# A change to a kernel

A Trainium2 kernel in raw Bass. Each change is traced through the code before it is run; then its result is given, and at the end why.

## The inputs

From the reference program:

~~~python
D_MODEL = 1024
BATCH = 1
SEQ = 1024
DEPTH = 2
DEC_BATCH = 8
DEC_SEQ = 16
PAST_LEN = 1024
CHUNK = 64
N_A = DEPTH // 2
N_B = DEPTH - N_A
HGRN_EXPAND = 128
A_WIDTH = D_MODEL
A_HEADS = A_WIDTH // HGRN_EXPAND
A_DK = HGRN_EXPAND
A_DV = A_WIDTH // A_HEADS
B_HEADS = 16
Q_LORA = 512
KV_LORA = 256
NOPE_DIM = 128
ROPE_DIM = 64
B_DV = 128
B_WIDTH = B_HEADS * B_DV
Q_BLOCK = 128
ROPE_BASE = 10000.0
EPS = 1e-6
NEG_INF = -1e30
ATTN_SCALE = (NOPE_DIM + ROPE_DIM) ** -0.5
ALPHA = (2 * DEPTH) ** 0.25
BETA = (8 * DEPTH) ** -0.25
kernel_name = 'hybrid_hgrn2_mla_yoco_stream_step'
_drawn_inputs = setup_inputs
def setup_inputs(seed: int = 0) -> dict:
    key = jax.random.key(seed)
    ks = jax.random.split(key, 20)
    nrm = lambda k, shp, s: jax.random.normal(k, shp, jnp.float32) * s
    return {
        'x_prompt': nrm(ks[0], (BATCH, SEQ, D_MODEL), 1.0),
        'x_sample': nrm(ks[1], (DEC_BATCH, DEC_SEQ, D_MODEL), 1.0),
        'state_hgrn': nrm(ks[2], (N_A, DEC_BATCH, A_HEADS, A_DK, A_DV), 0.5),
        'cache_ckv': nrm(ks[3], (DEC_BATCH, PAST_LEN, KV_LORA), 1.0),
        'cache_krope': nrm(ks[4], (DEC_BATCH, PAST_LEN, ROPE_DIM), 1.0),
        'w_in_a': nrm(ks[5], (N_A, D_MODEL, 4 * A_WIDTH), D_MODEL ** -0.5),
        'lb_gamma': nrm(ks[6], (N_A + 1, A_WIDTH), 0.1),
        'a_norm_g': 1.0 + nrm(ks[7], (N_A, A_DV), 0.02),
        'w_out_a': nrm(ks[8], (N_A, A_WIDTH, D_MODEL), BETA * A_WIDTH ** -0.5),
        'w_dkv': nrm(ks[9], (D_MODEL, KV_LORA + ROPE_DIM), D_MODEL ** -0.5),
        'kv_norm_g': 1.0 + nrm(ks[10], (KV_LORA,), 0.02),
        'w_uk': nrm(ks[11], (KV_LORA, B_HEADS, NOPE_DIM), KV_LORA ** -0.5),
        'w_uv': nrm(ks[12], (KV_LORA, B_HEADS, B_DV), KV_LORA ** -0.5),
        'w_in_b': nrm(ks[13], (N_B, D_MODEL, Q_LORA + B_WIDTH), D_MODEL ** -0.5),
        'q_norm_g': 1.0 + nrm(ks[14], (N_B, Q_LORA), 0.02),
        'w_uq': nrm(ks[15], (N_B, Q_LORA, B_HEADS * (NOPE_DIM + ROPE_DIM)), Q_LORA ** -0.5),
        'w_out_b': nrm(ks[16], (N_B, B_WIDTH, D_MODEL), BETA * B_WIDTH ** -0.5),
        'ln_g': 1.0 + nrm(ks[17], (DEPTH, D_MODEL), 0.02),
        'ln_b': nrm(ks[18], (DEPTH, D_MODEL), 0.02),
    }
def setup_inputs(seed=0):
    import zlib
    import numpy as np
    out = dict(_drawn_inputs(seed))
    spreads = {}
    factors = {'cache_ckv': 5.324,
     'cache_krope': 8.0,
     'a_norm_g': 8.0,
     'kv_norm_g': 2.73,
     'w_uk': 3.165,
     'q_norm_g': 8.0,
     'w_uq': 2.881}
    for name, (base, spread) in spreads.items():
        noise = np.random.default_rng([zlib.crc32(name.encode()), seed]).standard_normal(out[name].shape)
        drawn = base * np.exp(spread * noise) if base else spread * noise
        out[name] = jnp.asarray(drawn.astype(out[name].dtype))
    for name, factor in factors.items():
        out[name] = (out[name] * factor).astype(out[name].dtype)
    return out
~~~

## The kernel

This version passes the check below. Parts that the changes do not touch are left out, as marked.

~~~python
from contextlib import ExitStack
import numpy as np
import concourse.bass as bass
from concourse import mybir
F32 = mybir.dt.float32
F32R = mybir.dt.float32r
I32 = mybir.dt.int32
ACT = mybir.ActivationFunctionType
ALU = mybir.AluOpType
AX = mybir.AxisListType
P = 128
D = 1024
KD = D // P
SEQ, NSEQ, SLEN, PAST = 1024, 8, 16, 1024
T = SEQ + NSEQ * SLEN
NT = T // P
NPB = SEQ // P
TG = 384
NTG = T // TG
# ... lines 20 to 22 left out
HEADS, QL, KVL, RD, NOPE, DV = 16, 512, 256, 64, 128, 128
# ... lines 24 to 31 left out
def shape_constants():
# ... lines 33 to 44 left out
    half = RD // 2
    inv = np.power(f(10000.0), -np.arange(half, dtype=f) / f(half)).astype(f)
    ang = (pos[:, None] * inv[None, :]).astype(f)
    cos, sin = np.cos(ang).astype(f), np.sin(ang).astype(f)
    c["cos_nat"] = cos.reshape(NT, P, half).transpose(1, 0, 2).reshape(P, NT * half).copy()
    c["sin_nat"] = sin.reshape(NT, P, half).transpose(1, 0, 2).reshape(P, NT * half).copy()
# ... lines 51 to 79 left out
def round_high(nc, high, x):
    return nc.scalar.activation(high, x, ACT.Identity)
def round_low(nc, low, x, high):
    return nc.vector.tensor_tensor(low, x, high.bitcast(F32), ALU.subtract)
# ... lines 84 to 90 left out
def phase_mixer_a(nc, k, x_all):
# ... lines 92 to 94 left out
    with ExitStack() as ctx:
# ... lines 96 to 137 left out
        lb = m.sb("a_lb", [AH])
        oml = m.sb("a_oml", [AH])
        ang = m.sb("a_ang", [1])
        pj = m.ps("a_pj", [2, 3, BANK])
        gb = m.ps("a_gb", [2, BANK])
        x_loaded = [m.sem(f"a_x_loaded{i}") for i in range(3)]
        ident_loaded, x_turned, xh_done, xl_done = (m.sem("a_" + x) for x in ("ident_loaded", "x_turned", "xh_done", "xl_done"))
        w_loaded = [m.sem(f"a_w_loaded{i}") for i in range(2)]
        wh_ready, wl_ready, proj_done = m.sem("a_wh_ready"), m.sem("a_wl_ready"), m.sem("a_proj_done")
        const_loaded = m.sem("a_const_loaded")
        states_loaded, states_stored = m.sem("a_states_loaded"), m.sem("a_states_stored")
        final_stored, og_stored = m.sem("a_final_stored"), m.sem("a_og_stored")
        prep = m.sem("a_prep")
        zeroed = m.sem("a_zeroed")
        z_out, q_out, v_out, g_out = (m.sem(f"a_{x}_out") for x in "zqvg")
        g_step = m.sem("a_g_step")
        logf_done = m.sem("a_logf_done")
        key_done = m.sem("a_key_done")
        b_step = m.sem("a_b_step")
        gates = [m.sem(f"a_gate{i}") for i in range(4)]
        operand = [m.sem(f"a_operand{i}") for i in range(4)]
        pe_did = {s: m.sem(f"a_pe_{s}") for s in GLA_STEPS}
        out_of = {s: m.sem(f"a_out_{s}") for s in GLA_STEPS}
        spread_done = m.sem("a_spread")
        sq_done, ms_done, rs_step, on_ready = (m.sem("a_" + x) for x in
                                               ("sq_done", "ms_done", "rs_step", "on_ready"))
        state_step = m.sem("a_state_step")
        decay_done = m.sem("a_decay_done")
        early_done, late_done = m.sem("a_early_done"), m.sem("a_late_done")
        block = ctx.enter_context(nc.Block())
        x_banks = [gb[:, 0], gb[:, 1], pj[:, 1, 0], pj[:, 1, 1], pj[:, 1, 2]]
        def x_half(n):
            return slice(None), slice(4 * (n % 2), 4 * (n % 2) + 4), slice(n // 2 * P, n // 2 * P + P)
        def x_bank(n):
            return x_banks[n % len(x_banks)].rearrange("p (j q) -> p j q", j=4)
        def heads(eng, body):
            body(0, True, False)
            body(1, True, True)
            with eng.Fori(2, AH - 1) as h:
                body(h, True, True)
            body(AH - 1, True, True)
            body(AH, False, True)
        def step_out(eng, s, h):
            if s in ("S0", "S1"):
                eng.wait_ge(state_step, h * NPB + (4 * int(s[1]) + 4 - NPB))
            else:
                eng.wait_ge(out_of[s], h)
        def halves(x):
            b = x[:, 0:SEQ].rearrange("p (b c l) -> p b c l", c=2, l=CH)
            return b[:, :, 0], b[:, :, 1]
        def chunk_decay(c):
            d2 = decay[:, 0:NCH].rearrange("p (b c) -> p b c", c=2)
            return d2[:, :, c:c + 1].broadcast_to([P, NPB, CH])
        def chunks(x):
            return (x[:, 0:SEQ].rearrange("p (c l) -> p c l", l=CH),
                    x[:, SEQ:T].rearrange("p (c l) -> p c l", l=SLEN))
        @block.sync
        def _(sp):
            def load_w(h, c):
                if not (isinstance(h, int) and h == 0 and c < 2):
                    sp.wait_ge(w_loaded[c % 2], 16)
                    sp.wait_ge(wl_ready, h * 4 + (c - 1))
                sp.dma_start(w_raw[:, c % 2], w_in[:, :, bass.ds(h * P + COLUMN[c], P)]).then_inc(w_loaded[c % 2], 16)
            def body(h, proj, gla):
                if gla:
                    g = h - 1
                    if not (isinstance(h, int) and h == 1):
                        sp.wait_ge(states_stored, h * 16 - 16)
                    sp.dma_start(sts[:], d["state_hgrn"][0, :, bass.ds(g, 1)].rearrange("b o k v -> k (b o) v")).then_inc(states_loaded, 16)
                if proj:
                    load_w(h, 2)
                    load_w(h, 3)
                    if not (isinstance(h, int) and h == AH - 1):
                        load_w(h + 1, 0)
                        load_w(h + 1, 1)
                if gla:
                    g = h - 1
                    step_out(sp, "S1", h)
                    sp.dma_start(d["state_prompt"][0, 0, bass.ds(g, 1)].rearrange("o k v -> k (o v)"), st[:, 8]).then_inc(final_stored, 16)
                    sp.wait_ge(out_of["SS1"], h)
# ... lines 218 to 230 stand in the diff
            with nc.allow_non_contiguous_dma(reason="a few KB of vectors, once"):
                for row in range(2):
                    sp.dma_start(lbg[:, row, :], d["lb_gamma"][row].rearrange("(h p) -> p h", p=P)).then_inc(const_loaded, 16)
                sp.dma_start(ang[:], d["a_norm_g"].rearrange("o p -> p o")).then_inc(const_loaded, 16)
                for dst, src in loads:
                    sp.dma_start(dst[:], src).then_inc(const_loaded, 16)
            heads(sp, body)
            for s in (states_stored, final_stored, og_stored):
                sp.wait_ge(s, AH * 16)
        @block.tensor
        def _(pe):
            def tr(bank, slot, src):
                return nc.tensor.transpose(gb[:, bank, slot * P:(slot + 1) * P], src, k.ident[:])
            def blk(x, b):
                return x[:, b * P:(b + 1) * P]
            def step(i, h):
                s = GLA_STEPS[i]
                bank = i % 2
                if i >= 2:
                    step_out(pe, GLA_STEPS[i - 2], h)
                elif not (isinstance(h, int) and h == 1):
                    last = len(GLA_STEPS) - 1
                    pe.wait_ge(out_of[GLA_STEPS[last - (last - i) % 2]], h - 1)
                def out(slot, n=1):
                    return gb[:, bank, slot * P:(slot + n) * P]
                if s in ("V0", "V1"):
                    pe.wait_ge(v_out, h)
                    for j in range(4):
                        mm = tr(bank, j, blk(vt, 4 * int(s[1]) + j))
                elif s in ("K0", "K1"):
                    pe.wait_ge(operand[0], h)
                    for j in range(4):
                        mm = tr(bank, j, blk(kdec, 4 * int(s[1]) + j))
                elif s in ("C0", "C1"):
                    pe.wait_ge(operand[1], h)
                    pe.wait_ge(operand[2], h)
                    for j in range(4):
                        b = 4 * int(s[1]) + j
                        nc.tensor.matmul(out(j), blk(kin, b), blk(qin, b), start=True, stop=True)
                    pe.wait_ge(operand[0], h)
                    pe.wait_ge(operand[3], h)
                    for j in range(4):
                        b = 4 * int(s[1]) + j
                        mm = nc.tensor.matmul(gb[0:CH, bank, j * P + CH:(j + 1) * P], k_early[:, b], q_late[:, b], start=True, stop=True)
                elif s in ("S0", "S1"):
                    n = int(s[1])
                    pe.wait_ge(out_of[f"V{n}"], h)
                    pe.wait_ge(out_of[f"K{n}"], h)
                    for j in range(4):
                        mm = nc.tensor.matmul(out(j), kdn[:, j], vn[:, 4 * n + j], start=True, stop=True)
                elif s in ("O0", "O1"):
                    n = int(s[1])
                    pe.wait_ge(out_of[f"C{n}"], h)
                    step_out(pe, f"S{n}", h)
                    pe.wait_ge(operand[3], h)
                    for j in range(4):
                        b = 4 * n + j
                        mm = nc.tensor.matmul(out(j), sct[:, j], vn[:, b], start=True, stop=b == 0)
                        if b:
                            mm = nc.tensor.matmul(out(j), blk(qex, b), st[:, b], start=False, stop=True)
                elif s in ("OT0", "OT1", "SOT"):
                    n = ["OT0", "OT1", "SOT"].index(s)
                    pe.wait_ge(on_ready, h * 3 + (n - 2))
                    for j in range(4 if n < 2 else 1):
                        mm = tr(bank, j, on[:, j])
                elif s == "SI":
                    tr(bank, 0, blk(vt, NPB))
                    tr(bank, 1, blk(kdec, NPB))
                    mm = nc.tensor.matmul(out(2), blk(kin, NPB), blk(qin, NPB), start=True, stop=True)
                elif s == "SO":
                    pe.wait_ge(out_of["SI"], h)
                    pe.wait_ge(spread_done, h * 2)
                    pe.wait_ge(states_loaded, h * 16)
                    nc.tensor.matmul(out(0), sct8[:], vn[:, NPB], start=True, stop=False)
                    for i in range(NSEQ):
                        mm = nc.tensor.matmul(out(0), qdiag[:, i], sts[:, i], start=False, stop=i == NSEQ - 1)
                else:
# ... lines 308 to 315 stand in the diff
                    if n >= len(x_banks):
                        pe.wait_ge(xl_done, n - len(x_banks) + 1)
                    for j in range(4):
# ... lines 319 to 324 stand in the diff
                        step(i, h)
# ... lines 326 to 341 stand in the diff
                                         (k.act_h[:, kt, cols], k.act_l[:, kt, cols]),
                                         kt == 0, kt == KD - 1)
                            if kt == KD - 1 and tg == NTG - 1:
                                mm.then_inc(proj_done, 1)
                            if kt % 4 == 3:
                                if gla and 2 <= hook < 2 + len(GLA_STEPS):
                                    step(hook - 2, h)
                                hook += 1
            pe.wait_ge(ident_loaded, 16)
            heads(pe, body)
        @block.scalar
        def _(act):
            def high(h, c):
                act.wait_ge(w_loaded[c % 2], h * 32 + 16 * (c // 2 + 1))
                if not (isinstance(h, int) and h == 0 and c < 2):
                    act.wait_ge(proj_done, h * 4 + (c - 1))
                round_high(nc, w_h[:, c % 2], w_raw[:, c % 2]).then_inc(wh_ready, 1)
            def copy_o(s, n, h):
                act.wait_ge(pe_did[s], h)
                if not (isinstance(h, int) and h == 1 and n == 0):
# ... lines 362 to 373 stand in the diff
            def body(h, proj, gla):
                if proj and not (isinstance(h, int) and h == 0):
                    high(h, 1)
                if gla:
                    act.wait_ge(proj_done, h * 4)
                    if not (isinstance(h, int) and h == 1):
                        act.wait_ge(out_of["SOT"], h - 1)
                    nc.scalar.activation(sg[:].rearrange("p (a b) -> p a b", a=3), pj[:, 1, :, 0:TG], ACT.Sigmoid).then_inc(g_step, 1)
                    for n in range(2):
                        act.wait_ge(pe_did[f"V{n}"], h)
                        nc.scalar.copy(flat(vn[:, 4 * n:4 * n + 4]), gb[:, n]).then_inc(out_of[f"V{n}"], 1)
                if proj:
                    act.wait_ge(proj_done, h * 4 + 1)
                    if gla:
                        act.wait_ge(gates[2], h)
                    for dst, sign in ((fz, 1.0), (nz, -1.0)):
                        last = nc.scalar.activation(dst[:].rearrange("p (a b) -> p a b", a=3), pj[:, 0, :, 0:TG], ACT.Sigmoid, scale=sign)
                    last.then_inc(z_out, 1)
                    high(h, 2)
                if gla:
                    copy_o("O0", 0, h)
                if proj:
                    act.wait_ge(z_out, h + 1)
                    if isinstance(h, int):
                        a, b = oml[:, h:h + 1], lb[:, h:h + 1]
                    else:
                        a, b = oml[:, bass.ds(h, 1)], lb[:, bass.ds(h, 1)]
                    if isinstance(h, int) and h == 0:
                        act.wait_ge(prep, 7)
                    nc.scalar.activation(fz[:], fz[:], ACT.Ln, scale=a, bias=b).then_inc(logf_done, 1)
                    act.wait_ge(proj_done, h * 4 + 2)
                    if gla:
                        act.wait_ge(operand[2], h)
                        act.wait_ge(operand[3], h)
                    nc.scalar.copy(qq[:].rearrange("p (a b) -> p a b", a=3), pj[:, 1, :, 0:TG]).then_inc(q_out, 1)
                    high(h, 3)
                if gla:
                    copy_o("O1", 1, h)
                    copy_o("SO", 2, h)
                if proj:
                    act.wait_ge(proj_done, h * 4 + 3)
                    if gla:
                        act.wait_ge(pe_did["SI"], h)
                    nc.scalar.copy(vt[:].rearrange("p (a b) -> p a b", a=3), pj[:, 0, :, 0:TG]).then_inc(v_out, 1)
                    if not (isinstance(h, int) and h == AH - 1):
                        high(h + 1, 0)
                    act.wait_ge(b_step, h * 2 + 2)
                    for i, (dst, src, sc) in enumerate(((kdec, nz, 1.0), (kin, bm, -1.0), (qin, bm, 1.0), (qex, bb, 1.0))):
                        if gla:
                            act.wait_ge(pe_did["SO"], h)
                        nc.scalar.activation(dst[:], src[:], ACT.Exp, scale=sc).then_inc(gates[i], 1)
            heads(act, body)
        @block.gpsimd
        def _(pool):
            for x in (flat(sct[:]), sct8[:], flat(qdiag[:])):
                nc.gpsimd.memset(x, 0.0).then_inc(zeroed, 1)
            nc.gpsimd.memset(mhalf[:], -0.5).then_inc(zeroed, 1)
            nc.gpsimd.memset(eps[:], EPS).then_inc(zeroed, 1)
            pool.wait_ge(zeroed, 5)
            def body(h, proj, gla):
                if gla:
                    def norm(n):
                        w = 4 if n < 2 else 1
                        pool.wait_ge(ms_done, h * 3 + (n - 2))
                        nc.gpsimd.tensor_tensor(rs[:, 0:w], ms[:, 0:w], eps[:, 0:w], ALU.add).then_inc(rs_step, 1)
                        pool.wait_ge(rs_step, h * 6 + (2 * n - 5))
                        nc.gpsimd.tensor_tensor(rs[:, 0:w], rs[:, 0:w], mhalf[:, 0:w], ALU.pow).then_inc(rs_step, 1)
                    pool.wait_ge(zeroed, 5)
                    pool.wait_ge(operand[3], h)
                    q = qdiag[:]
                    diag = bass.AP(q.tensor, q.offset, [q.ap[0], [P + SLEN, NSEQ], [1, SLEN]])
                    nc.gpsimd.tensor_copy(diag, qex[:, SEQ:T].rearrange("p (a b) -> p a b", a=NSEQ)).then_inc(spread_done, 1)
                    norm(0)
                    pool.wait_ge(out_of["SI"], h)
                    v8 = vn[:, NPB:NPB + 1].broadcast_to([P, NSEQ, P])
                    nc.gpsimd.tensor_tensor(vexp[:], v8, member[:].rearrange("p (a o) -> p a o", o=1).broadcast_to([P, NSEQ, P]), ALU.mult).then_inc(spread_done, 1)
                    norm(1)
                    norm(2)
                if proj:
                    (k0, k1), (kk0, kk1) = halves(kdec), halves(kk)
                    pool.wait_ge(gates[0], h + 1)
                    nc.gpsimd.tensor_tensor(k_early[:], k0, kk0, ALU.mult).then_inc(early_done, 1)
                    nc.gpsimd.tensor_tensor(k1, k1, kk1, ALU.mult)
                    nc.gpsimd.tensor_tensor(kdec[:, SEQ:T], kdec[:, SEQ:T], kk[:, SEQ:T], ALU.mult)
                    pool.wait_ge(gates[1], h + 1)
                    nc.gpsimd.tensor_tensor(kin[:], kin[:], kk[:], ALU.mult).then_inc(operand[1], 1)
                    pool.wait_ge(early_done, h + 1)
                    pool.wait_ge(decay_done, h * 3 + 2)
                    nc.gpsimd.tensor_tensor(k0, k_early[:], chunk_decay(1), ALU.mult).then_inc(operand[0], 1)
            pool.wait_ge(const_loaded, 16 * 7)
            heads(pool, body)
        @block.vector
        def _(dve):
# ... lines 467 to 478 stand in the diff
            for row in range(2):
                nc.vector.tensor_tensor(lbg[:, row], lbg[:, row], lbs[:], ALU.subtract).then_inc(prep, 1)
            dve.wait_ge(prep, 4)
            nc.vector.tensor_tensor(lbs[:], lbe[:, 0], lbe[:, 1], ALU.add).then_inc(prep, 1)
            dve.wait_ge(prep, 5)
            nc.vector.reciprocal(lbs[:], lbs[:]).then_inc(prep, 1)
            dve.wait_ge(prep, 6)
            nc.vector.tensor_tensor(lb[:], lbe[:, 0], lbs[:], ALU.mult)
            nc.vector.tensor_tensor(oml[:], lbe[:, 1], lbs[:], ALU.mult).then_inc(prep, 1)
            dve.wait_ge(prep, 7)
            dve.wait_ge(zeroed, 5)
            def body(h, proj, gla):
                def bank(s):
                    return gb[:, GLA_STEPS.index(s) % 2]
                def keys(n):
                    dve.wait_ge(pe_did[f"K{n}"], h)
                    nc.vector.tensor_copy(flat(kdn[:]), bank(f"K{n}")).then_inc(out_of[f"K{n}"], 1)
                def scores(n):
                    dve.wait_ge(zeroed, 5)
                    dve.wait_ge(pe_did[f"C{n}"], h)
                    nc.vector.copy_predicated(flat(sct[:]), mask_p[:], bank(f"C{n}")).then_inc(out_of[f"C{n}"], 1)
                def states(n):
                    dve.wait_ge(pe_did[f"S{n}"], h)
                    if n == 0:
                        dve.wait_ge(operand[3], h)
                    if n == 1 and not (isinstance(h, int) and h == 1):
                        dve.wait_ge(final_stored, h * 16 - 16)
                    for j in range(4):
                        c = 4 * n + j
                        to = st[:, c + 1]
                        cs = bank(f"S{n}")[:, j * P:(j + 1) * P]
                        if c == 0:
                            last = nc.vector.tensor_copy(to, cs)
                        else:
                            dve.wait_ge(state_step, h * NPB + (c - NPB))
                            last = nc.vector.scalar_tensor_tensor(out=to, in0=st[:, c], scalar=decay_b[:, c:c + 1], in1=cs, op0=ALU.mult, op1=ALU.add)
                        last.then_inc(state_step, 1)
                def square(n):
                    w = 4 if n < 2 else 1
                    dve.wait_ge(out_of[("O0", "O1", "SO")[n]], h)
                    if n == 0:
                        if not (isinstance(h, int) and h == 1):
                            dve.wait_ge(pe_did["SOT"], h - 1)
                    else:
                        dve.wait_ge(pe_did[f"OT{n - 1}"], h)
                    nc.vector.scalar_tensor_tensor(out=on[:, 0:w], in0=osb[:, 0:w], scalar=1.0 / P, in1=osb[:, 0:w], op0=ALU.mult, op1=ALU.mult).then_inc(sq_done, 1)
                    dve.wait_ge(sq_done, h * 3 + (n - 2))
                    nc.vector.tensor_reduce(ms[:, 0:w], on[:, 0:w], AX.X, ALU.add).then_inc(ms_done, 1)
                def normed(n):
                    w = 4 if n < 2 else 1
                    dve.wait_ge(rs_step, h * 6 + (2 * n - 4))
                    nc.vector.tensor_tensor(on[:, 0:w], osb[:, 0:w], rs[:, 0:w].rearrange("p (a o) -> p a o", o=1).broadcast_to([P, w, P]), ALU.mult).then_inc(on_ready, 1)
                def gated(s, n):
                    dve.wait_ge(pe_did[s], h)
                    if n == 0 and not (isinstance(h, int) and h == 1):
                        dve.wait_ge(og_stored, h * 16 - 16)
                    w = 4 * P if n < 2 else P
                    cols = slice(4 * P * n, 4 * P * n + w)
                    nc.vector.scalar_tensor_tensor(out=og[:, cols], in0=bank(s)[:, 0:w], scalar=ang[:, 0:1], in1=sg[:, cols], op0=ALU.mult, op1=ALU.mult).then_inc(out_of[s], 1)
                def sample_states(n):
                    dve.wait_ge(pe_did[f"SS{n}"], h)
                    for j in range(4):
                        i = 4 * n + j
                        last = nc.vector.scalar_tensor_tensor(out=sts[:, i], in0=sts[:, i], scalar=decay[:, NCH + i:NCH + i + 1], in1=bank(f"SS{n}")[:, j * P:(j + 1) * P], op0=ALU.mult, op1=ALU.add)
                    last.then_inc(out_of[f"SS{n}"], 1)
                if proj and not (isinstance(h, int) and h == 0):
                    low(h, 1)
                if gla:
                    dve.wait_ge(g_step, h)
                    nc.vector.tensor_tensor(sg[:].rearrange("p (a b) -> p a b", a=3), pj[:, 1, :, 0:TG], sg[:].rearrange("p (a b) -> p a b", a=3), ALU.mult).then_inc(g_out, 1)
                    dve.wait_ge(gates[3], h)
                    keys(0)
                    scores(0)
                    states(0)
                if gla:
                    square(0)
                if proj:
                    low(h, 2)
                    dve.wait_ge(z_out, h + 1)
                    o1 = oml[:, h:h + 1] if isinstance(h, int) else oml[:, bass.ds(h, 1)]
# ... lines 559 to 572 left out
                if proj:
# ... lines 574 to 585 left out
                    low(h, 3)
# ... lines 587 to 595 left out
                if proj:
                    if not (isinstance(h, int) and h == AH - 1):
                        low(h + 1, 0)
# ... lines 599 to 654 left out
def middle_programs(nc, k, m, kept_at, heads):
    d = k.d
    nk = KD
    half = RD // 2
# ... lines 659 to 665 left out
    first = Arena(nc, (kept_at, kept_at + size))
# ... lines 667 to 678 left out
    cos = few.take("m_cos", [NT, half])
    sin = few.take("m_sin", [NT, half])
# ... lines 681 to 712 left out
    rt = late.take("m_rt", [2, 2, half])
# ... lines 714 to 722 left out
    def pc(i):
        return bank[:, 3 * (i % 2):3 * (i % 2) + 3, 0:TG]
# ... lines 725 to 846 left out
    def _(pe):
# ... lines 848 to 854 left out
        def body(t, par, ge1, ge2):
# ... lines 856 to 859 left out
            for kt in range(nk):
                if not ge1:
                    pe.wait_ge(first_low, kt // GP + 1)
                    pe.wait_ge(wl_ready, kt + 1)
                for h in range(2):
                    cols = slice(h * BANK, (h + 1) * BANK)
                    last = product(nc, py(par)[:, h], (g_h[:, par, kt], g_l[:, par, kt]),
                                   (w_h[:, kt, cols], w_l[:, kt, cols]), kt == 0, kt == nk - 1)
# ... lines 868 to 871 left out
        def columns(i, tg):
            cols = slice(tg * TG, (tg + 1) * TG)
            for kt in range(KD):
                mm = product(nc, pc(i)[:, tg], (c_h[:, i % 2, kt], c_l[:, i % 2, kt]),
                             (k.act_h[:, kt, cols], k.act_l[:, kt, cols]), kt == 0, kt == KD - 1)
            if tg == NTG - 1:
                mm.then_inc(c_done, 1)
        for i in range(2):
            pe.wait_ge(cl_ready, i + 1)
            pe.wait_ge(sum_done, NT - 1 + i)
            for tg in range(NTG - 1):
# ... lines 883 to 886 left out
        for i in range(2):
            columns(i, NTG - 1)
        def column_tile(i):
            pe.wait_ge(cl_ready, i + 1)
            columns_free(pe, i - 2)
            for tg in range(NTG):
# ... lines 893 to 897 left out
        def latent(t):
# ... lines 899 to 904 left out
            for kt in range(KD):
                cols = slice(t * P, (t + 1) * P)
                mm = product(nc, bank[:, 6 + t % 2, 0:KV], (k.act_h[:, kt, cols], k.act_l[:, kt, cols]),
                             (kvw_h[:, kt], kvw_l[:, kt]), kt == 0, kt == KD - 1)
# ... lines 909 to 1036 left out
    def _(dve):
# ... lines 1038 to 1110 left out
        def latent(t):
# ... lines 1112 to 1121 left out
            both = lambda a: a[:, t:t + 1].broadcast_to([P, 2, half])
# ... lines 1123 to 1125 left out
            for copy in range(2):
                nc.vector.tensor_tensor(krn[:, par, copy, 0:half], rt[:, 0, 0], rt[:, 1, 1], ALU.subtract)
                last = nc.vector.tensor_tensor(krn[:, par, copy, half:], rt[:, 1, 0], rt[:, 0, 1], ALU.add)
# ... lines 1129 to 1181 left out
def place_of(u):
    G, half = unit(u)
    e, g = ORDER[G]
    return e, 2 * g + half, g
# ... lines 1186 to 1205 left out
def heads_programs(nc, k, m, kept_at):
# ... lines 1207 to 1260 left out
    def rope_part(tg, i, n=1):
        at = (0, 3 * TG, PB * SEQ - 3 * TG)[tg] + i * TG
        return flat_p[:, at:at + n * TG]
# ... lines 1264 to 1270 left out
    def load_w(sp, pr, first):
        if not first:
            sp.wait_ge(S["wl_ready"], pr * WPARTS)
            sp.wait_ge(S["proj_done"], pr * NP + (STEP["UT"] + 1 - NP))
        for e in range(2):
            for at, col, w in ((e * NOPE, 0, NOPE), (2 * NOPE + e * RD, NOPE, RD)):
                sp.dma_start(uq(w_raw)[:, :, at:at + w], d["w_uq"][0].rearrange("(a p) e -> p a e", p=P)[:, :, bass.ds(pr * (2 * QD) + (e * QD + col), w)]).then_inc(S["uq_loaded"], 16)
        for dst, src in ((uk, "w_uk"), (uv, "w_uv")):
            sp.dma_start(dst(w_raw), d[src].rearrange("(a p) h n -> p a (h n)", p=P)[:, :, bass.ds(pr * GQ, GQ)]).then_inc(S["ukv_loaded"], 16)
    def load_first(sp):
        load_w(sp, 0, True)
# ... lines 1282 to 1285 left out
    def _(sp):
# ... lines 1287 to 1293 left out
        def body(pr, first, last):
            load_gate(pr, 0, first)
            load_gate(pr, 1, first)
            if not last:
                load_w(sp, pr + 1, False)
# ... lines 1299 to 1331 left out
    def _(pe):
        def W(v, a, c):
            return v(w_h)[:, a, c], v(w_l)[:, a, c]
        def proj(pr, s, first):
# ... lines 1336 to 1356 left out
            elif s[0] in "QR":
                tg = int(s[-1])
                cols = slice(tg * TG, tg * TG + TG)
                for a in range(4):
# ... lines 1361 to 1365 left out
                    mm = product(nc, bank[:, b, 0:TG], left, (k.cq_h[:, a, cols], k.cq_l[:, a, cols]), a == 0, a == 3)
# ... lines 1367 to 1465 left out
    def _(act):
        def proj(pr, s, first):
            i, b = STEP[s], bank[:, place(s, first)]
            if s[0] == "R":
# ... lines 1470 to 1473 left out
                if tg == 2:
                    if not first:
                        act.wait_ge(S["qr_stored"], pr * 16)
                    nc.scalar.copy(qr[0:RD], rope_sums(tg)[:, :, SEQ - 2 * TG:TG])
                nc.scalar.activation(rq[0:RD, :, tg * TG:tg * TG + TG], rope_sums(tg), ACT.Identity, scale=SCALE).then_inc(S["rq_high"], 1)
# ... lines 1479 to 1486 left out
            elif s[0] == "Q":
                e, tg = "AB".index(s[1]), int(s[2])
                if tg == 2:
                    nc.scalar.copy(qs[:, e], b[:, SEQ - 2 * TG:TG]).then_inc(S["qs_ready"], 1)
                nc.scalar.activation(qn_h[:, e, tg * TG:tg * TG + TG], b[:, 0:TG], ACT.Identity, scale=SCALE).then_inc(S["proj_high"], 1)
# ... lines 1492 to 1497 left out
        def shift(pr, tg, first):
            act.wait_ge(S["rope_cos"], pr * 3 + tg + 1)
            x = bank[:, place(f"R{tg}", first), 0:TG]
# ... lines 1501 to 1510 left out
        def turned(pr, u):
            for i, (uu, place, w) in enumerate(TSTEPS):
# ... lines 1513 to 1515 left out
                G, half = unit(u)
                if half == 0 and G >= 2 and place == 1:
                    act.wait_ge(S["pv_done"], pr * NG + G - 1)
                q = slice(half * P, half * P + P)
# ... lines 1520 to 1570 left out
    def _(dve):
        def cosines(pr, tg, first):
            dve.wait_ge(S["proj_done"], pr * NP + STEP[f"R{tg}"] + 1)
            x = bank[:, place(f"R{tg}", first), 0:TG]
            nc.vector.tensor_tensor(rope_part(tg, 0), x, cos[:, tg * TG:tg * TG + TG], ALU.mult).then_inc(S["rope_cos"], 1)
        def sines(pr, tg):
# ... lines 1577 to 1579 left out
            nc.vector.tensor_tensor(x, x, sin[:, tg * TG:tg * TG + TG], ALU.mult).then_inc(S["rope_sin"], 1)
# ... lines 1581 to 1586 left out
        def rope_low(pr, tg):
            dve.wait_ge(S["rq_high"], pr * 3 + tg + 1)
            c = slice(tg * TG, tg * TG + TG)
            scaled_low(rq[RD:P, :, c], rope_sums(tg), rq[0:RD, :, c]).then_inc(S["rq_out"], 1)
        def scaled_low(out, x, high):
            return nc.vector.scalar_tensor_tensor(out=out, in0=x, scalar=SCALE, in1=high.bitcast(F32), op0=ALU.mult, op1=ALU.subtract)
        def proj(pr, s, first):
# ... lines 1594 to 1597 left out
            elif s[0] == "Q":
                e, tg = "AB".index(s[1]), int(s[2])
                at = (slice(None), e, slice(tg * TG, tg * TG + TG))
                scaled_low(qn_l[at], b[:, 0:TG], qn_h[at]).then_inc(S["proj_out"], 1)
# ... lines 1602 to 1620 left out
        def turned(pr, u):
            for i, (uu, place, w) in enumerate(TSTEPS):
# ... lines 1623 to 1625 left out
                G, half = unit(u)
                at = (slice(None), slice(place, place + w), slice(half * P, half * P + P))
# ... lines 1628 to 1713 left out
def samples_programs(nc, k, m, kept_at, heads):
# ... lines 1715 to 1964 left out
    def _(act):
        def high(x, i, par):
            if isinstance(i, int) and i < NSEQ and x not in turns(i):
                return
            n, at = turn_number(i, x)
            j = int(x[1])
            if x[0] == "K":
                if j == 0 and not (isinstance(i, int) and i == 0):
                    act.wait_ge(S["s_done"], i * 2)
                return keys_high(act, j, n, at, 1 - par)
            b = bank[:, at]
            if j == 0 and not (isinstance(i, int) and i == 0):
                act.wait_ge(S["o_done"], i)
            act.wait_ge(S["t_done"], n + 1)
            if j < 4:
                o = round_high(nc, pt_h[:, 4 * (j % 2):4 * (j % 2) + 4, j // 2 * P:j // 2 * P + P], b.rearrange("p (a q) -> p a q", a=4))
            else:
                o = round_high(nc, pt_h[0:SLEN, KB], b[0:SLEN, 0:2 * P])
            o.then_inc(S["t_high"], 1)
# ... lines 1984 to 2006 left out
        def body(i, par, first, last):
            cache_high(i, par, 0)
            high("W1", i, par)
            cache_high(i, par, 1)
            for x in ("W4", "W2"):
                high(x, i, par)
            exp(i, 0)
            high("W3", i, par)
            normed(i, 0)
            for x in ("K0", "K1"):
                high(x, i, par)
            exp(i, 1)
            high("K2", i, par)
            normed(i, 1)
            for x in ("K3", "K4"):
                high(x, i, par)
            if not last:
                q_high(act, i + 1, 1 - par)
            high("K5", i, par)
            cache_high(i, par, 2)
            high("K6", i, par)
            if not first:
                result(i - 1)
            high("W0", i, par)
        seqs(act, body)
        for x in BEFORE:
            high(x, NSEQ, 0)
        k.output.first_high(act)
        result(NSEQ - 1)
    def scaled_low(out, x, high):
        return nc.vector.scalar_tensor_tensor(out=out, in0=x, scalar=SCALE, in1=high.bitcast(F32), op0=ALU.mult, op1=ALU.subtract)
# ... lines 2038 to 2065 left out
    def _(dve):
        def low(x, i, par):
            if isinstance(i, int) and i < NSEQ and x not in turns(i):
                return
            n, at = turn_number(i, x)
            j = int(x[1])
            if x[0] == "K":
                return keys_low(dve, j, n, at, 1 - par)
            b = bank[:, at]
            dve.wait_ge(S["t_high"], n + 1)
            if j < 4:
                to = (slice(None), slice(4 * (j % 2), 4 * (j % 2) + 4), slice(j // 2 * P, j // 2 * P + P))
                o = round_low(nc, pt_l[to], b.rearrange("p (a q) -> p a q", a=4), pt_h[to])
            else:
                o = round_low(nc, pt_l[0:SLEN, KB], b[0:SLEN, 0:2 * P], pt_h[0:SLEN, KB])
            o.then_inc(S["t_out"], 1)
# ... lines 2082 to 2095 left out
        def body(i, par, first, last):
            cache_low(i, par, 0)
            low("W1", i, par)
            cache_low(i, par, 1)
            low("W4", i, par)
            largest(i, 0)
            low("W2", i, par)
            inverted(i, 0)
            for x in ("W3", "K0"):
                low(x, i, par)
            largest(i, 1)
            low("K1", i, par)
            inverted(i, 1)
            for x in ("K2", "K3", "K4"):
                low(x, i, par)
            if not last:
                q_low(dve, i + 1, 1 - par)
            low("K5", i, par)
            cache_low(i, par, 2)
            for x in ("K6", "W0"):
                low(x, i, par)
        seqs(dve, body)
        for x in BEFORE:
            low(x, NSEQ, 0)
# ... lines 2120 to 2129 left out
def output_programs(nc, k, m, kept_at, middle, heads, samples):
# ... lines 2131 to 2139 left out
    first = Arena(nc, (kept_at, samples.kr_at), (heads.stage_at, heads.stage_at + 4 * STAGE))
# ... lines 2141 to 2232 left out
    def _(pe):
        def columns(t, kt):
            for h in range(2):
                cols = slice(h * BANK, (h + 1) * BANK)
                gh, gl, _ = g[kt // GP]
                wh, wl, _ = w[kt]
                mm = product(nc, py(t)[:, h], (gh[:, kt % GP, t % 3], gl[:, kt % GP, t % 3]), (wh[:, cols], wl[:, cols]), kt == 0, kt == nk - 1)
            if kt == nk - 1:
                mm.then_inc(y_done, 1)
            elif t == 0 and kt % GP == GP - 1:
                mm.then_inc(part_done, 1)
        for kt in range(nk):
            pe.wait_ge(first_low, F0 + kt // GP + 1)
            pe.wait_ge(wl_ready, W0 + kt + 1)
            for t in range(first_tiles):
                if kt == 0 and t == first_tiles - 1:
                    pe.wait_ge(samples.S["o_out"], NSEQ)
                columns(t, kt)
            if kt == 3:
                for j in range(4):
                    samples.project_values(pe, j)
        for t in range(first_tiles, NT):
# ... lines 2255 to 2257 left out
            for kt in range(nk):
                if t == first_tiles and kt % GP == 0:
                    pe.wait_ge(next_low, kt // GP + 1)
                    if kt == 0:
                        pe.wait_ge(samples.S["uv_out"], 4)
                columns(t, kt)
# ... lines 2264 to 2357 left out
def encoder(nc, d):
# ... lines 2359 to 2364 left out
    with nc.sbuf_tensor("ident", [P, P], F32) as k.ident:
        with ExitStack() as low:
# ... lines 2367 to 2423 left out
~~~

## The check

Each version is built for the chip and then run in the instruction-level simulator with its race detector on. The run must end, and the outputs must be finite and agree with the reference within bounds. A version can fail by a data race, a semaphore race, a deadlock, NaN or inf, wrong values, a read of memory that it has not written, or a refusal by the build. The simulator fills memory that was never written with NaN and refuses most reads of bytes that still belong to an earlier tile.

## Change 1, to the kernel above

~~~diff
--- before.py
+++ after.py
@@ -218,13 +218,14 @@
                     sp.dma_start(d["state_sample"][0, :, bass.ds(g, 1)].rearrange("b o k v -> k (b o) v"), sts[:]).then_inc(states_stored, 16)
                     sp.wait_ge(out_of["SOT"], h)
                     sp.dma_start(d["scratch_o"][bass.ds(g, 1)].rearrange("o p t -> p (o t)"), og[:]).then_inc(og_stored, 16)
-            load_w(0, 0)
             sp.dma_start(k.ident[:], d["ident"]).then_inc(ident_loaded, 16)
             for t in range(NT):
                 if t >= 3:
                     sp.wait_ge(x_turned, 2 * (t - 2))
                 sp.dma_start(xn[:, t % 3, :], x_all(t)).then_inc(x_loaded[t % 3], 16)
-                if t == 2:
+                if t == 1:
+                    load_w(0, 0)
+                if t == 5:
                     load_w(0, 1)
             loads = [(mask_p, d["mask_prompt"]), (mask_s, d["mask_sample"]), (restart, d["restart"]),
                      (member, d["member"])]
@@ -308,8 +309,8 @@
                     n = int(s[2])
                     mm = nc.tensor.matmul(out(0, 4), kd8[:], flat(vexp[:, 4 * n:4 * n + 4]), start=True, stop=True)
                 mm.then_inc(pe_did[s], 1)
-            def turn_x(tg):
-                for n in range(tg * 2 * TG // P, (tg + 1) * 2 * TG // P):
+            def turn_x(first, last):
+                for n in range(first, last):
                     t = n // 2
                     if n % 2 == 0:
                         pe.wait_ge(x_loaded[t % 3], 16 * (t // 3 + 1))
@@ -319,6 +320,12 @@
                         c = 4 * (n % 2) + j
                         last = nc.tensor.transpose(x_bank(n)[:, j], xn[:, t % 3, c * P:(c + 1) * P], k.ident[:])
                     last.then_inc(x_turned, 1)
+            XG = 2 * TG // P
+            def first_product(tg, kt):
+                half = tg * XG
+                pe.wait_ge(xl_done, half + (XG - 1 if kt < 4 else XG))
+                if tg < NTG - 1 and kt in (2, 4, 6):
+                    turn_x(half + XG + kt - 2, half + XG + kt)
             def body(h, proj, gla):
                 if not proj:
                     for i in range(len(GLA_STEPS)):
@@ -326,16 +333,17 @@
                     return
                 hook = 0
                 for c in range(4):
+                    if isinstance(h, int) and h == 0 and c == 0:
+                        turn_x(0, XG)
                     pe.wait_ge(wl_ready, h * 4 + c + 1)
                     if c >= 2:
                         pe.wait_ge((z_out, q_out)[c - 2], h + 1)
                     elif gla:
                         pe.wait_ge((v_out, g_out)[c], h)
                     for tg in range(NTG):
-                        if isinstance(h, int) and h == 0 and c == 0:
-                            turn_x(tg)
-                            pe.wait_ge(xl_done, (tg + 1) * 2 * TG // P)
                         for kt in range(KD):
+                            if isinstance(h, int) and h == 0 and c == 0:
+                                first_product(tg, kt)
                             cols = slice(tg * TG, (tg + 1) * TG)
                             mm = product(nc, pj[:, c % 2, tg, 0:TG],
                                          (w_h[:, c % 2, kt], w_l[:, c % 2, kt]),
@@ -362,12 +370,12 @@
                     act.wait_ge(on_ready, h * 3 + (n - 3))
                 w = 4 * P if n < 2 else P
                 nc.scalar.copy(flat(osb[:])[:, 0:w], gb[:, GLA_STEPS.index(s) % 2, 0:w]).then_inc(out_of[s], 1)
-            high(0, 0)
             for n in range(2 * NT):
                 act.wait_ge(x_turned, n + 1)
                 round_high(nc, k.act_h[x_half(n)], x_bank(n)).then_inc(xh_done, 1)
-                if n == 6:
-                    high(0, 1)
+                if n == 3:
+                    high(0, 0)
+            high(0, 1)
             act.wait_ge(const_loaded, 16 * 7)
             act.wait_ge(prep, 3)
             nc.scalar.activation(flat(lbe[:]), flat(lbg[:]), ACT.Exp).then_inc(prep, 1)
@@ -467,12 +475,12 @@
             def low(h, c):
                 dve.wait_ge(wh_ready, h * 4 + c + 1)
                 round_low(nc, w_l[:, c % 2], w_raw[:, c % 2], w_h[:, c % 2]).then_inc(wl_ready, 1)
-            low(0, 0)
             for n in range(2 * NT):
                 dve.wait_ge(xh_done, n + 1)
                 round_low(nc, k.act_l[x_half(n)], x_bank(n), k.act_h[x_half(n)]).then_inc(xl_done, 1)
-                if n == 6:
-                    low(0, 1)
+                if n == 3:
+                    low(0, 0)
+            low(0, 1)
             dve.wait_ge(const_loaded, 16 * 7)
             nc.vector.tensor_tensor(lbs[:], lbg[:, 0], lbg[:, 1], ALU.max).then_inc(prep, 1)
             dve.wait_ge(prep, 1)
~~~

### Trace

1. Hunks in order.
   - SP: `load_w(0, 0)` moves from before the `ident` DMA to after x tile 1, and `load_w(0, 1)` from after tile 2 to after tile 5. This touches `w_raw` slots 0 and 1 and `w_loaded[0]`, `w_loaded[1]`.
   - PE helper: `turn_x(tg)` becomes `turn_x(first, last)`. It touches `x_banks`, `xn`, `x_turned` and `xl_done`.
   - PE helper: new `XG` and `first_product(tg, kt)` add waits on `xl_done` and put transposes inside the product loop.
   - PE body: `turn_x(0, XG)` now stands before the `wl_ready` wait, and `first_product` runs per `kt` for head 0, column 0.
   - ACT: `high(0, 0)` moves to after n = 3, `high(0, 1)` to after the loop. This touches `w_h` and `wh_ready`.
   - DVE: `low(0, 0)` moves to after n = 3, `low(0, 1)` to after the loop. This touches `w_l` and `wl_ready`.

2. Numbers. `XG = 2 * TG // P` is 768 / 128 = 6, with NTG = 3, KD = 8, and 18 halves in all. Half n belongs to tile n // 2 and fills `act_h`/`act_l` slots 0..3 for even n, 4..7 for odd n. Each group tg reads three tiles: halves 0..5, 6..11, 12..17.

3. Is every half transposed exactly once and in order? `turn_x(0, 6)` gives n = 0..5. In tg = 0, kt = 2, 4, 6 call `turn_x(half + XG + kt - 2, half + XG + kt)`, which is (6, 8), (8, 10), (10, 12). In tg = 1, half = 6 gives (12, 14), (14, 16), (16, 18). In tg = 2 the test `tg < NTG - 1` stops it. The total is 18, ascending, so `x_turned` counts as ACT's `act.wait_ge(x_turned, n + 1)` expects. Inside `turn_x` the parameter `last` is overwritten by the transpose result, but `range(first, last)` has already been evaluated.

4. Does the weaker wait for kt < 4 cover what the product reads? For tg = 0, kt 0..3 reads slots 0..3 of tiles 0, 1, 2, which are halves 0, 2, 4. The wait is `xl_done >= 5`, and DVE increments it in n order, so halves 0..4 are done. For kt >= 4, halves 1, 3, 5 need `xl_done >= 6`, as written. For tg = 1 the values are 11 (halves 6, 8, 10) and 12; for tg = 2 they are 17 (12, 14, 16) and 18. Each low part follows `dve.wait_ge(xh_done, n + 1)`, so the high part is covered by the same count. The five is exactly enough.

5. Could ACT or DVE overwrite columns PE is reading? While PE runs tg = 0, halves 6..11 are written. `x_half` puts them in columns 384..767, and tg = 0 reads 0..383. Half 5 may still be written during kt 0..3, but it lies in slots 4..7. These element sets are disjoint.

6. PSUM. There are five x banks: `gb[:, 0]`, `gb[:, 1]`, and three of `pj[:, 1]`. Products of c = 0 write `pj[:, c % 2, tg]`, which is `pj[:, 0, tg]`, another bank. Transposes now fall between matmuls of an open accumulation group. The Trainium skill's PSUM page says a first matmul clears only the bits of its own 2 KiB bank over the written quadrants, so the open group in `pj[:, 0, tg]` keeps its bits.
   Bank reuse: n >= 5 waits `xl_done >= n - 4`, so half n - 5 has been read by DVE, and by ACT before it through `xh_done`. For n = 5 that is 1, for n = 11 it is 7, for n = 17 it is 13. No two engines meet in a bank.
   The c = 1 product writes `pj[:, 1]`. PE reached `xl_done >= 18` at tg = 2, kt = 4, so the last reads of those banks are over.

7. Deadlock at the start? PE's n = 0..5 need x tiles 0..2 and, for n = 5, `xl_done >= 1`; none needs a weight. ACT does n = 0..3, then `high(0, 0)` waits `w_loaded[0] >= 16`. SP issues that DMA after tile 1 with no wait, because h = 0 and c < 2 skip both. DVE does n = 0..3, then `low(0, 0)` waits `wh_ready >= 1`, which ACT gives. PE's `wl_ready >= 1` follows. ACT and DVE then finish 4 and 5, which brings `xl_done` to 6. The start closes without a cycle.

8. Middle and end. SP tiles 3, 4, 5 wait `x_turned` 2, 4, 6, all met by the first six halves. After tile 5 comes `load_w(0, 1)`, with no wait. Tiles 6, 7, 8 wait 8, 10, 12, met at tg = 0, kt = 2, 4, 6. PE needs tile 3 at tg = 0, kt = 2 and tile 6 at tg = 1, kt = 2, both issued by then. PE's `xl_done >= 11` in tg = 1 needs only halves 6..10, turned during tg = 0. `high(0, 1)` after n = 17 needs `w_loaded[1] >= 16`, long issued, and no `proj_done`. `low(0, 1)` then gives `wl_ready` = 2, on which PE's c = 1 waits. That is late but acyclic.

9. Is `xn` reused safely? Tile t overwrites slot t % 3 after `x_turned >= 2 * (t - 2)`, which means both halves of tile t - 3 are transposed. For t = 8 that is 12, so halves 10 and 11 of tile 5 are done. `x_loaded[t % 3]` has one DMA in flight at a time, because the next is issued only after PE consumed the former; partial counts of two DMAs cannot mix.

10. Weight semaphores. `load_w(0, 2)` waits `w_loaded[0] >= 16` and `wl_ready >= 1`, so slot 0 has been read by ACT and DVE. `load_w(0, 3)` waits `w_loaded[1] >= 16` and `wl_ready >= 2`. `wh_ready` and `wl_ready` still count column 0, then column 1. The first-column `w_h` write has no earlier reader.

11. Moved tail. ACT's `const_loaded` and `prep` waits follow `high(0, 1)`, and DVE's follow `low(0, 1)`. The constants are issued by SP after tile 8, which depends only on `x_turned >= 12`. PE does not wait on `prep` in the printed lines of c = 0 and 1. `ident_loaded` is still awaited before `heads(pe, body)`. Placement of buffers in the omitted lines is unknown; the weight accesses move later, while `xn` and the constants keep their order.

12. Weighing. No fault was found in order, count, bank or range. The riskiest new access is the kt 0..3 product while odd halves are still being written; `pe.wait_ge(xl_done, half + (XG - 1 if kt < 4 else XG))` closes it, because the last even half is number `half + 4`. The forecast is a pass.

Verdict before the run: it passes the check (chance of passing: 90 in 100).

### Result

The version passed the check. It also gave the right result on a Trainium2 chip.

## Why change 1 passed

A near version deadlocked:

~~~text
DeadlockException: Deadlock detected!
simulate(): machine quiescent with 29 timeline(s) still parked — deadlock:
  core 0 I-2037: parked on SemWait { wait: SyncWait { sync_type: semaphore, id: 104, ant_name: Some("a_x_turned"), wait_mode: sem_ge_imm, wait_value: Some(1), wait_reg: None }, receive_overhead_ns: 8 }
  core 0 I-210: parked on SemWait { wait: SyncWait { sync_type: semaphore, id: 110, ant_name: Some("a_wl_ready"), wait_mode: sem_ge_imm, wait_value: Some(1), wait_reg: None }, receive_overhead_ns: 12 }
[cut]
~~~

From that version to this one:

~~~diff
--- before.py
+++ after.py
@@ -324,6 +324,4 @@
             def first_product(tg, kt):
                 half = tg * XG
-                if tg == 0 and kt == 0:
-                    turn_x(0, XG)
                 pe.wait_ge(xl_done, half + (XG - 1 if kt < 4 else XG))
                 if tg < NTG - 1 and kt in (2, 4, 6):
@@ -336,4 +334,6 @@
                 hook = 0
                 for c in range(4):
+                    if isinstance(h, int) and h == 0 and c == 0:
+                        turn_x(0, XG)
                     pe.wait_ge(wl_ready, h * 4 + c + 1)
                     if c >= 2:
~~~

The easiest place to break was head 0, column 0. The change makes the first weight halves depend on the x halves: `high(0, 0)` and `low(0, 0)` now follow `if n == 3:` in loops that begin with `act.wait_ge(x_turned, n + 1)` and `dve.wait_ge(xh_done, n + 1)`. So `wl_ready` cannot reach 1 before four halves are transposed.

PE must therefore transpose before it waits for weights. `turn_x(0, XG)` stands above `pe.wait_ge(wl_ready, h * 4 + c + 1)` and needs only `ident`, x tiles 0 to 2 and, at n = 5, `xl_done >= 1`. SP loads `ident` first, then x tiles 0 to 2 with no wait.

The near version kept that call inside `first_product`, reached only after the `wl_ready` wait. Its message fits: I-210 parked on `a_wl_ready` for 1 (likely PE), I-2037 on `a_x_turned` for 1 (likely ACT, at n = 0). PE waits for weights, weights wait for x, x waits for PE. The rule comes from the code: each engine's stream stops at an unmet wait. The message confirms it.

The trace in hindsight. The forecast was right. Step 7 decided it: the first six transposes need no weight, ACT and DVE do halves 0 to 3, then `wl_ready` reaches 1. The near run confirms that this order matters. The recounted values hold: six halves per group, 18 in all; `xl_done` 5/6, 11/12, 17/18; bank waits 1, 7, 13; tile waits 2 to 12. Step 12 ranks the early product above the start-up order; its closing line holds, but the near run broke at the order that step 7 closed. Step 11 leaves buffer placement open, and the body of `product` is left out too; the passing run settles both doubts for the simulator only, while the chip result is reported separately as right.

To carry over. When a change moves one producer's preparation behind another in a consumer engine's loop, walk the first trip from semaphore value zero and check that the engine feeding that loop does its part before it waits on the moved result.
